# A change to a kernel

A Trainium2 kernel in raw Bass. Each change is traced through the code before it is run; then its result is given, and at the end why.

## The inputs

From the reference program:

~~~python
D_MODEL = 1024
BATCH = 1
SEQ = 512
DEPTH = 2
HEAD_DIM = 64
QBLOCK = 128
N_A = 8
N_B = 8
N_B_KV = 2
WINDOW = 128
N_C = 8
N_IDX = 8
D_IDX = 32
TOPK_MAX = 256
N_D = 8
Q_LORA = 256
KV_LORA = 128
QK_NOPE = 64
QK_ROPE = 32
V_DIM = 64
ROPE_THETA = 10000.0
REL_BUCKETS = 32
REL_MAX_EXACT = 16
REL_MAX_DIST = 128
REL_SLOTS = N_B + N_C
D_FF = 4 * D_MODEL
EPS = 1e-6
EVEN_SIZES = (N_A * HEAD_DIM, N_A * HEAD_DIM, N_A * HEAD_DIM, N_A,
              N_B * HEAD_DIM, N_B_KV * HEAD_DIM, N_B_KV * HEAD_DIM)
EVEN_IN = sum(EVEN_SIZES)
EVEN_OUT = N_A * HEAD_DIM + N_B * HEAD_DIM
ODD_SIZES = (N_C * HEAD_DIM, HEAD_DIM, HEAD_DIM,
             N_IDX * D_IDX, D_IDX, N_IDX,
             Q_LORA, KV_LORA, QK_ROPE)
ODD_IN = sum(ODD_SIZES)
ODD_OUT = N_C * HEAD_DIM + N_D * V_DIM
kernel_name = "hybrid_fox_swa_dsa_mla_trunk"
_drawn_inputs = setup_inputs
def setup_inputs(seed: int = 0) -> dict:
    key = jax.random.key(seed)
    ks = jax.random.split(key, 20)
    NE = (DEPTH + 1) // 2
    NO = DEPTH // 2
    f32 = jnp.float32
    def nrm(k, shape, fan_in):
        return jax.random.normal(k, shape, f32) * (fan_in ** -0.5)
    def gain(k, shape):
        return 1.0 + 0.02 * jax.random.normal(k, shape, f32)
    return {
        "x": jax.random.normal(ks[0], (BATCH, SEQ, D_MODEL), f32),
        "norm_mix_e": gain(ks[1], (NE, D_MODEL)),
        "w_in_e": nrm(ks[2], (NE, D_MODEL, EVEN_IN), D_MODEL),
        "b_forget": 2.0 + 0.5 * jax.random.normal(ks[3], (NE, N_A), f32),
        "sink_logits": 0.5 * jax.random.normal(ks[4], (NE, N_B), f32),
        "w_out_e": nrm(ks[5], (NE, EVEN_OUT, D_MODEL), EVEN_OUT),
        "norm_mix_o": gain(ks[6], (NO, D_MODEL)),
        "w_in_o": nrm(ks[7], (NO, D_MODEL, ODD_IN), D_MODEL),
        "norm_cq": gain(ks[8], (NO, Q_LORA)),
        "norm_ckv": gain(ks[9], (NO, KV_LORA)),
        "w_uq": nrm(ks[10], (NO, Q_LORA, N_D * (QK_NOPE + QK_ROPE)), Q_LORA),
        "w_ukv": nrm(ks[11], (NO, KV_LORA, N_D * (QK_NOPE + V_DIM)), KV_LORA),
        "w_out_o": nrm(ks[12], (NO, ODD_OUT, D_MODEL), ODD_OUT),
        "norm_mlp": gain(ks[13], (DEPTH, D_MODEL)),
        "w_mlp1": nrm(ks[14], (DEPTH, D_MODEL, D_FF), D_MODEL),
        "w_mlp2": nrm(ks[15], (DEPTH, D_FF, D_MODEL), D_FF),
        "rel_bias": 0.5 * jax.random.normal(ks[16], (REL_BUCKETS, REL_SLOTS), f32),
        "norm_final": gain(ks[17], (D_MODEL,)),
    }
def setup_inputs(seed=0):
    import zlib
    import numpy as np
    out = dict(_drawn_inputs(seed))
    spreads = {}
    factors = {'norm_mix_e': 4.436,
     'sink_logits': 8.0,
     'norm_mix_o': 5.97,
     'norm_cq': 8.0,
     'norm_ckv': 8.0,
     'norm_final': 2.868}
    for name, (base, spread) in spreads.items():
        noise = np.random.default_rng([zlib.crc32(name.encode()), seed]).standard_normal(out[name].shape)
        drawn = base * np.exp(spread * noise) if base else spread * noise
        out[name] = __import__('jax').numpy.asarray(drawn.astype(out[name].dtype))
    for name, factor in factors.items():
        out[name] = (out[name] * factor).astype(out[name].dtype)
    return out
~~~

## The kernel

This version passes the check below. Parts that the changes do not touch are left out, as marked.

~~~python
from contextlib import ExitStack
import numpy as np
import concourse.bass as bass
from concourse import mybir
F32 = mybir.dt.float32
F32R = mybir.dt.float32r
BF16 = mybir.dt.bfloat16
ALU = mybir.AluOpType
ACT = mybir.ActivationFunctionType
AX = mybir.AxisListType
P = 128
D = 1024
KT = D // P
S = 512
NQ = S // P
DFF = 4 * D
GROUPS = DFF // D
EPS = 1e-6
NEG = -1e30
TAKEN = -3e38
HD = 64
NH = 8
W = 128
N_IDX, D_IDX = 8, 32
TOPK = min(256, S // 4)
ROUNDS = TOPK // 8
EARLY_ROUNDS = 12
ROPE = 32
Q_LORA, KV_LORA = 256, 128
BUCKETS, MAX_EXACT, MAX_DIST = 32, 16, 128
EVEN_IN, ODD_IN = 2312, 1352
C_LEN, B_LEN = S + P - 1, 2 * W + P - 1
def shape_constants():
    def bucket(n):
        nf = np.float32(max(n, MAX_EXACT)) / np.float32(MAX_EXACT)
        large = MAX_EXACT + int(np.float32(np.log(nf)) / np.float32(np.log(MAX_DIST / MAX_EXACT))
                                * np.float32(BUCKETS - MAX_EXACT))
        return n if n < MAX_EXACT else min(large, BUCKETS - 1)
# ... lines 39 to 60 left out
N_CONST = 14
NORMS = ("mix_e", "mlp0", "mix_o", "cq", "ckv", "mlp1", "final")
NORM_TILES = (KT, KT, KT, 2, 1, KT, KT)
SQ_BEFORE = {k: sum(NORM_TILES[:i]) for i, k in enumerate(NORMS)}
ADD_BEFORE = {k: sum(NORM_TILES[:i]) - i for i, k in enumerate(NORMS)}
XG_BEFORE = {"mix_e": 0, "mlp0": KT, "mix_o": 2 * KT, "mlp1": 3 * KT, "final": 4 * KT}
def slab_plan():
    even = [("fa", 1536)] + [(f"ka{i}", 512 + P * i) for i in range(4)] + [(f"qa{i}", P * i) for i in range(4)] \
        + [(f"va{i}", 1024 + P * i) for i in range(4)] + [("kb", 2056), ("vb", 2184)] \
        + [(f"qb{i}", 1544 + P * i) for i in range(4)]
    odd = [("nar", 896), ("qi0", 640), ("qi1", 768), ("kv", 512), ("cq0", 936), ("cq1", 1064), ("ckv", 1192)] \
        + [(f"qc{i}", P * i) for i in range(4)]
    return even, odd
EVEN, ODD = slab_plan()
# ... lines 75 to 80 left out
N_END = N_MLP1 + 2 * KT * GROUPS
NAR = N_IN1
GAIN = {"mix_e": 0, "mlp0": 8, "mix_o": 16, "mlp1": 24, "final": 32, "cq": 40, "ckv": 42}
N_GAIN = 43
def trunk(nc, x, norm_mix_e, w_in_e, b_forget, sink_logits, w_out_e, norm_mix_o, w_in_o, norm_cq, norm_ckv,
          w_uq, w_ukv, w_out_o, norm_mlp, w_mlp1, w_mlp2, rel_bias, norm_final,
          c_onehot, c_fixed, c_rope, out):
    with ExitStack() as ctx:
        def sb(name, shape, dt=F32):
            return ctx.enter_context(nc.sbuf_tensor(name, shape, dt))
        def sem(name):
            return ctx.enter_context(nc.semaphore(name))
        bank = [ctx.enter_context(nc.psum_tensor(f"bank{i}", [P, 512], F32)) for i in range(8)]
        bias_rows = nc.dram_tensor("bias_rows", (2 * NH, 1024), F32, kind="Internal").ap()
# ... lines 95 to 101 left out
        rstd_q = sb("rstd_q", [P, S])
# ... lines 103 to 105 left out
        tbuf = sb("tbuf", [P, 2, S])
# ... lines 107 to 132 left out
        USIZE = 19456
        ur = sb("ur", [P, USIZE], F32R)
        at = [0]
        def take(words):
            at[0] += words
            assert at[0] <= USIZE, at[0]
            return ur[:, at[0] - words:at[0]]
        def tiles(n, w=S):
            return take(n * w).rearrange("p (n w) -> p n w", n=n)
# ... lines 142 to 158 left out
        qd = (tiles(2), tiles(2))
        kd = (tiles(2), tiles(2))
# ... lines 161 to 168 left out
        SC = {1: (0, 256), 2: (256, 384), 3: (640, 512)}
# ... lines 170 to 247 left out
        dq_taken = sem("dq_taken")
        dq_t = sem("dq_t")
        dq_hi = sem("dq_hi")
        dq_lo = sem("dq_lo")
# ... lines 252 to 259 left out
        class Steps:
            def __init__(self, eng, s):
                self.eng, self.s, self.n = eng, s, 0
            def done(self, ins):
                ins.then_inc(self.s, 1)
                self.n += 1
                return self.n
            def wait(self, n=None):
                self.eng.wait_ge(self.s, self.n if n is None else n)
            def link(self, ins):
                self.done(ins)
                self.wait()
        def weights_of(n):
            def block(w, col, width=P, row=0, rows=D):
                return w[row:row + rows, col:col + width].rearrange("(k p) n -> p k n", p=P)
            if n < N_OUT0:
                name, col = EVEN[n]
                return block(w_in_e[0], col, NH if name == "fa" else P)
            if n < N_MLP0:
                return block(w_out_e[0], P * (n - N_OUT0))
            if N_IN1 <= n < N_OUT1:
                return block(w_in_o[0], ODD[n - N_IN1][1])
            return block(w_out_o[0], P * (n - N_OUT1))
        def raw_count(n):
            extra = 48 if n >= NAR and n % 2 == NAR % 2 else 0
            return 16 * (n // 2 + 1) + extra
        def pj(n):
            return bank[4 + n % 4]
        norms = []
        def units(j):
            if attention(j) == "B":
                return [(0, 0, 0, 130, 0), (1, 0, 130, 258, 130), (2, 1, 0, 258, 388), (3, 2, 0, 258, 646)]
            return [(0, 0, 0, 128, 0), (2, 0, 128, 384, 128), (1, 1, 0, 256, 512), (3, 2, 0, 512, 768)]
        def unit_of(j, blk):
            return [u for u in units(j) if u[0] == blk][0]
        def attention(j):
            return "ABDC"[j // NH]
        def pt_parts(j):
            if attention(j) == "B":
                return [(0, 3, 0, 0, 256), (1, 3, 256, 128, 256), (2, 4, 0, 256, 256), (3, 4, 256, 384, 128)]
            return [(0, 3, 0, 0, 512), (1, 4, 0, 128, 384), (3, 4, 384, 384, 128), (2, 5, 0, 256, 256)]
        def pt_banks(j):
            return [(3, 512), (4, 384)] if attention(j) == "B" else [(3, 512), (4, 512), (5, 256)]
        PT_COL = {3: 0, 4: 512, 5: 1024}
        def pt_before(j):
            return sum(len(pt_banks(i)) for i in range(j))
        def out_tile(j):
            h = j % NH
            return {"A": 0, "B": 4, "C": 0, "D": 4}[attention(j)] + h // 2, 64 * (h % 2)
        def strip_count(j):
            return sum(1 for i in range(j + 1) if attention(i) in "BC" and i % 2 == j % 2)
        def t5_rank(j):
            return sum(1 for i in range(j) if attention(i) in "BC")
        def prep_rank(j):
            return sum(1 for i in range(j) if attention(i) in "ABC")
        def head_steps(first, last):
            return range(first - 3, last)
        block = ctx.enter_context(nc.Block())
        @block.sync
        def _(sp):
            def load_slab(n, src=None):
                if n >= 2:
                    sp.wait_ge(w_hi, n - 1)
                    sp.wait_ge(w_lo, n - 1)
                if n == NAR:
                    w = w_in_o[0]
                    dst = raw[:, n % 2, :].rearrange("p (k n) -> p k n", k=KT)
                    for c0, c1, d0 in ((896, 960, 0), (1320, 1352, 64), (1336, 1352, 96), (1320, 1336, 112)):
                        sp.dma_start(dst[:, :, d0:d0 + c1 - c0],
# ... lines 329 to 349 left out
            def load_mlp(layer, n0):
                with sp.Fori(0, GROUPS) as g:
                    load_mlp_group(layer, n0, g)
            def load_strip(j):
                slot = j % 2
                if attention(j - 2) in "BC":
                    sp.wait_ge(prep_ready, prep_rank(j - 2) + 1)
                if attention(j) == "B":
                    row, off, width, c0 = j % NH, C_LEN, 2 * W, 2
                else:
                    row, off, width, c0 = NH + j % NH, 0, S, 0
                src = bias_rows[row:row + 1, off:off + width + P - 1]
                src = bass.AP(src.tensor, src.offset, [[1, P], [1, width]])
                sp.dma_start(strip_raw[:, slot, c0:c0 + width], src).then_inc(strip_loaded[slot], 16)
# ... lines 364 to 410 left out
        def _(pe):
            mm = nc.tensor.matmul
            def product(dst, lhs, rhs, start=True, stop=True, check=True):
                mm(dst, lhs[0], rhs[0], start=start, stop=False, skip_group_check=not check)
                mm(dst, lhs[0], rhs[1], start=False, stop=False, skip_group_check=not check)
                return mm(dst, lhs[1], rhs[0], start=False, stop=stop, skip_group_check=not check)
            def slab(n, slot, dst, acts, tile_wait=None, width=P):
                pe.wait_ge(w_hi, n + 1)
                pe.wait_ge(w_lo, n + 1)
                for k in range(KT):
                    if tile_wait:
                        tile_wait(k)
                    cols = slice(width * k, width * (k + 1))
                    last = product(dst, (wh[:, slot, cols], wl[:, slot, cols]), (acts[0][:, k, :], acts[1][:, k, :]),
                                   start=k == 0, stop=k == KT - 1)
                last.then_inc(slab_done, 1)
            def sum_squares(norm):
                if norm == "ckv":
                    pe.wait_ge(norm_ready, NORMS.index(norm))
                    pe.wait_ge(sq_ready, SQ_BEFORE[norm] + 1)
                else:
                    pe.wait_ge(sq_added, ADD_BEFORE[norm] + NORM_TILES[NORMS.index(norm)] - 1)
                for a in range(NQ):
                    last = mm(bank[0][:, a:a + 1], sqsum[:, P * a:P * (a + 1)], ones[:, 0:1], start=True, stop=True)
                last.then_inc(sum_ready, 1)
            def spread(norm):
                pe.wait_ge(diag_ready, NORMS.index(norm) + 1)
                mm(bank[0][:, :], ones[:, :], sq[:, 0, :], start=True, stop=True).then_inc(spread_done, 1)
            def turn_values(n, b):
                pe.wait_ge(slab_taken, n + 1)
                for a in range(NQ):
                    last = nc.tensor.transpose(bank[b][:, P * a:P * (a + 1)], tbuf[:, n % 2, P * a:P * (a + 1)],
                                               ident[:, :])
                last.then_inc(vt_ready, 1)
            def mlp_group(n0, H0, norm, g):
                base = n0 + 16 * g
                for s in range(2 * KT):
                    n = base + s
                    pe.wait_ge(slab_taken, n - 3)
                    if s < KT:
                        wait = (lambda k: pe.wait_ge(xg_lo, XG_BEFORE[norm] + k + 1)) if s == 0 else None
                        slab(n, (n0 + s) % 2, pj(n0 + s)[:, :], (xh, xl), wait)
                    else:
                        wait = (lambda k: pe.wait_ge(h_lo, 8 * g + (H0 + k + 1))) if s == KT else None
                        slab(n, (n0 + s) % 2, pj(n0 + s)[:, :], hid, wait)
                    if s == 0 and isinstance(g, int):
# ... lines 457 to 459 left out
            def mlp(n0, H0, norm):
                mlp_group(n0, H0, norm, 0)
                with pe.Fori(1, GROUPS) as g:
                    mlp_group(n0, H0, norm, g)
            def scores(j):
                kind, h, slot = attention(j), j % NH, j % 2
                r = 64 * (h % 2)
                if kind in "ABC":
                    pe.wait_ge(prep_ready, prep_rank(j) + 1)
                if kind == "D":
                    pe.wait_ge(dq_lo, 2 * (h + 1))
                if j == NH:
                    pe.wait_ge(p_lo, len(EVEN))
                if j == 3 * NH:
                    pe.wait_ge(mask_ready, 1)
                if j == 2 * NH:
                    pe.wait_ge(dv_lo, 4)
                for i, (blk, b, col, width, _) in enumerate(units(j)):
                    if i == 0 or units(j)[i - 1][1] != b:
                        if j not in (0, 2 * NH):
                            pe.wait_ge(exp_done, 3 * (j - 1) + b + 1)
                    qs = slice(P * blk, P * (blk + 1))
                    last_in_bank = i + 1 == len(units(j)) or units(j)[i + 1][1] != b
                    if kind == "B":
                        t = h // 2
                        kv = h // 4
                        dst = bank[b][:, col:col + width]
                        c0 = 0 if width == 258 else 128
                        if c0 == 0:
                            mm(dst, flip_r[:, :], strip_h[:, slot, 0:258], start=True, stop=False)
                            mm(dst, flip_r[:, :], strip_l[:, slot, 0:258], start=False, stop=False)
                        else:
                            mm(dst[:, 0:2], flip_r[:, :], strip_h[:, slot, 0:2], start=True, stop=False)
                            mm(dst[:, 0:2], flip_r[:, :], strip_l[:, slot, 0:2], start=False, stop=True)
                            mm(dst[:, 2:130], flip_r[:, :], strip_h[:, slot, 130:258], start=True, stop=False)
                            mm(dst[:, 2:130], flip_r[:, :], strip_l[:, slot, 130:258], start=False, stop=False)
                        k0 = max(blk - 1, 0) * P
                        ks = slice(k0, k0 + width - 2)
                        last = product(dst[:, 2:width], (qb[0][r:r + 64, t, qs], qb[1][r:r + 64, t, qs]),
                                       (kb[0][r:r + 64, kv, ks], kb[1][r:r + 64, kv, ks]), start=False)
                    else:
                        dst = bank[b][:, col:col + width]
                        if kind == "A":
                            t = h // 2
                            mm(dst, fl[:, qs], gf[:, slot, 0:width], start=True, stop=False)
                            product(dst, (qa[0][r:r + 64, t, qs], qa[1][r:r + 64, t, qs]),
                                    (ka[0][r:r + 64, t, 0:width], ka[1][r:r + 64, t, 0:width]), start=False, stop=False)
                            last = mm(dst[:, P * blk:P * (blk + 1)], ident_b[:, :], causal[:, :], start=False, stop=True)
                        elif kind == "D":
                            product(dst, (qd[0][0:96, slot, qs], qd[1][0:96, slot, qs]),
                                    (kd[0][0:96, slot, 0:width], kd[1][0:96, slot, 0:width]), start=True, stop=False)
                            last = mm(dst[:, P * blk:P * (blk + 1)], ident_b[:, :], causal[:, :], start=False, stop=True)
                        else:
                            t = h // 2
                            off = S - width
                            mm(dst, flip_r[:, :], strip_h[:, slot, off:S], start=True, stop=False)
                            mm(dst, flip_r[:, :], strip_l[:, slot, off:S], start=False, stop=False)
                            if blk:
                                c0, w = SC[blk]
                                mm(dst, ident_b[:, :], mask_c[:, c0:c0 + w], start=False, stop=False)
                            last = product(dst, (qc[0][r:r + 64, t, qs], qc[1][r:r + 64, t, qs]),
                                           (kc[0][r:r + 64, 0:width], kc[1][r:r + 64, 0:width]), start=False)
                    if last_in_bank:
                        last.then_inc(scores_ready, 1)
            def turn_probs(j):
                slot = j % 2
                if j == 0:
                    pe.wait_ge(slab_taken, N_OUT0)
                if j == 2 * NH:
                    pe.wait_ge(slab_taken, N_OUT1)
                pe.wait_ge(probs_ready, 4 * (j + 1))
                done = None
                parts = pt_parts(j)
                for i, (kt, b, col, q0, nq) in enumerate(parts):
                    if (i == 0 or parts[i - 1][1] != b):
                        before = [x for x in range(j) if x // (2 * NH) == j // (2 * NH) and any(bb == b for bb, _ in pt_banks(x))]
                        if before:
                            x = before[-1]
                            k = [bb for bb, _ in pt_banks(x)].index(b)
                            pe.wait_ge(pt_lo, pt_before(x) + k + 1)
                    for q in range(q0, q0 + nq, P):
                        blk = q // P
                        _, _, _, width, pcol = unit_of(j, blk)
                        if attention(j) == "B":
                            c = pcol + (2 if kt == blk - 1 or blk == 0 else 130)
                        else:
                            c = pcol + P * kt
                        done = nc.tensor.transpose(bank[b][:, col + q - q0:col + q - q0 + P],
                                                   probs[:, slot, c:c + P], ident[:, :])
                    if i + 1 == len(parts) or parts[i + 1][1] != b:
                        done.then_inc(pt_ready, 1)
            def values(j):
                kind, h = attention(j), j % NH
                if j not in (0, 2 * NH):
                    pe.wait_ge(o_lo, j)
                for i, (kt, b, col, q0, nq) in enumerate(pt_parts(j)):
                    k = [bb for bb, _ in pt_banks(j)].index(b)
                    pe.wait_ge(pt_lo, pt_before(j) + k + 1)
                    pc = PT_COL[b] + col
                    t = h // 2
                    v = {"A": lambda a: va[a][:, kt, P * t:P * (t + 1)],
                         "B": lambda a: vb[a][:, h // 4, P * kt:P * (kt + 1)],
                         "D": lambda a: vd[a][:, kt, P * t:P * (t + 1)],
                         "C": lambda a: vc[a][:, kt, :]}[kind]
                    last = product(bank[6][:, q0:q0 + nq], (v(0), v(1)),
                                   (probT_h[:, pc:pc + nq], probT_l[:, pc:pc + nq]),
                                   start=i == 0, stop=i == 3, check=kind != "B")
                last.then_inc(o_ready, 1)
            def latent_head(h):
                pe.wait_ge(dq_taken, 2 * h) if h else None
                for k in range(2):
                    last = product(bank[7][:, :], (wuq[0][:, k, P * h:P * (h + 1)], wuq[1][:, k, P * h:P * (h + 1)]),
                                   (cq[0][:, k, :], cq[1][:, k, :]), start=k == 0, stop=k == 1)
                last.then_inc(dq_ready, 1)
                pe.wait_ge(dq_taken, 2 * h + 1)
                product(bank[7][0:64, :], (wuk[0][:, HD * h:HD * (h + 1)], wuk[1][:, HD * h:HD * (h + 1)]),
                        ckv).then_inc(dq_ready, 1)
            def heads(first, last):
                for s in head_steps(first, last):
                    if first <= s + 2 < last:
                        scores(s + 2)
                    if first <= s:
                        values(s)
                    if first <= s + 1 < last:
                        turn_probs(s + 1)
                    if first <= s + 3 < last and attention(s + 3) == "D":
                        latent_head((s + 3) % NH)
            def out_projection(n0, first, last):
                for m in range(KT):
                    n = n0 + m
                    if m == 0:
                        pe.wait_ge(pt_lo, pt_before(last))
                        pe.wait_ge(o_lo, last)
                    if m >= 4:
                        pe.wait_ge(slab_taken, n - 3)
                    slab(n, n % 2, pj(n)[:, :], (xh, xl))
            pe.wait_ge(consts_loaded, 16 * N_CONST)
            pe.wait_ge(memsets_done, 1)
            for a in range(NQ):
# ... lines 599 to 612 left out
            for n in range(N_OUT0):
# ... lines 614 to 619 left out
                dst = pj(n)[0:NH, :] if name == "fa" else pj(n)[:, :]
                slab(n, n % 2, dst, (xh, xl), (lambda k: pe.wait_ge(xg_lo, k + 1)) if n == 0 else None, width)
                if n == 0:
                    sum_squares("mix_e")
# ... lines 624 to 636 left out
            for i in range(3):
                n = N_IN1 + i
                pe.wait_ge(slab_taken, n - 3)
                slab(n, n % 2, pj(n)[:, :], (xh, xl), (lambda k: pe.wait_ge(xg_lo, 2 * KT + k + 1)) if i == 0 else None)
                if i == 0:
                    sum_squares("mix_o")
# ... lines 643 to 675 left out
            def turn_latent_values(t):
                pe.wait_ge(dv_taken, t + 1)
                if t >= 2:
                    pe.wait_ge(dv_lo, t - 1)
                for a in range(NQ):
                    last = nc.tensor.transpose(bank[3 * (t % 2)][:, P * a:P * (a + 1)],
                                               tbuf[:, t % 2, P * a:P * (a + 1)], ident[:, :])
                last.then_inc(dvt_ready, 1)
# ... lines 684 to 709 left out
        def _(act):
            def copy(dst, src, scale=1.0):
                return nc.scalar.activation(dst, src, ACT.Copy, scale=scale)
            def split(slot, loaded, free, width=P):
                act.wait_ge(raw_loaded[slot], loaded)
                if free is not None:
                    act.wait_ge(slab_done, free)
                copy(wh[:, slot, 0:KT * width], raw[:, slot, 0:KT * width]).then_inc(w_hi, 1)
            def split_slab(n):
                if n < N_END:
                    split(n % 2, raw_count(n), n - 1 if n >= 2 else None, NH if n == 0 else P)
            def square(norm, m, src, wait=None):
                if wait is not None:
                    act.wait_ge(*wait)
                if m == 0:
                    if NORMS.index(norm):
                        act.wait_ge(sum_ready, NORMS.index(norm))
                    dst = sqsum[:, :]
                else:
                    dst = sq[:, m % 2, :]
                    if m >= 3:
                        act.wait_ge(sq_added, ADD_BEFORE[norm] + m - 2)
                nc.scalar.activation(dst, src, ACT.Square).then_inc(sq_ready, 1)
            def root(norm):
                act.wait_ge(rec_ready, NORMS.index(norm) + 1)
                nc.scalar.activation(fin[:, 2, :], fin[:, 1, :], ACT.Sqrt).then_inc(root_ready, 1)
            def normed_hi(norm, m):
                copy(xh[:, m, :], xT[:, m, :], gain[:, GAIN[norm] + m:GAIN[norm] + m + 1]).then_inc(xg_hi, 1)
            def projected(p, name, n):
# ... lines 739 to 766 left out
                elif name == "kv":
# ... lines 768 to 771 left out
                    for d in range(2):
                        last = copy(vc[0][:, :, HD * d:HD * (d + 1)], b[:, :, HD:P])
                    last.then_inc(p_hi, 1)
                elif name[0:2] == "cq" or name == "ckv":
# ... lines 776 to 784 left out
            def forget_gate(p):
                t0, s0, s1 = tbuf[0:NH, 0, :], sq[0:NH, 0, :], sq[0:NH, 1, :]
                act.wait_ge(fg_in, 1)
                nc.scalar.activation(s1, s0, ACT.Exp).then_inc(fg_out, 1)
                act.wait_ge(fg_in, 2)
                nc.scalar.activation(s1, s0, ACT.Ln).then_inc(fg_out, 1)
                act.wait_ge(fg_in, 3)
                copy(fl[0:NH, :], rstd_q[0:NH, :]).then_inc(p_hi, 1)
            def hidden(n, slot, H):
                act.wait_ge(h32, H + 1)
                copy(hid[0][:, slot, :], sq[:, slot % 2, :]).then_inc(h_hi, 1)
            def mlp_group(n0, H0, g, norm=None):
                for s in range(2 * KT):
                    n = 16 * g + (n0 + s)
# ... lines 799 to 810 left out
            def mlp(n0, H0, norm, following):
                root(norm)
                with act.Fori(0, GROUPS - 1) as g:
                    mlp_group(n0, H0, g)
                mlp_group(n0, H0, GROUPS - 1, following)
            def strip(j):
                slot = j % 2
                width = 258 if attention(j) == "B" else S
                act.wait_ge(strip_loaded[slot], 16 * strip_count(j))
                if attention(j) == "B":
                    act.wait_ge(sink_set, j % NH + 1)
                if attention(j - 2) in "BC":
                    act.wait_ge(scores_ready, 3 * (j - 1))
                copy(strip_h[:, slot, 0:width], strip_raw[:, slot, 0:width]).then_inc(strip_hi_ready, 1)
            def heads(first, last):
                for s in head_steps(first, last):
                    if first <= s + 3 < last and attention(s + 3) in "BC":
                        strip(s + 3)
                    if first <= s:
                        for k, (b, w) in enumerate(pt_banks(s)):
                            act.wait_ge(pt_ready, pt_before(s) + k + 1)
                            if k == 0 and s:
                                act.wait_ge(o_ready, s)
                            copy(probT_h[:, PT_COL[b]:PT_COL[b] + w], bank[b][:, 0:w]).then_inc(pt_hi, 1)
                    if first <= s + 2 < last:
                        j = s + 2
                        slot = j % 2
                        if j >= 2:
                            act.wait_ge(pt_ready, pt_before(j - 1))
                        us = units(j)
                        for i, (blk, b, col, w, pc) in enumerate(us):
                            act.wait_ge(max_ready, 3 * j + b + 1)
                            e = nc.scalar.activation(probs[:, slot, pc:pc + w], bank[b][:, col:col + w], ACT.Exp,
                                                     bias=negmax[:, slot, blk:blk + 1],
                                                     accum_out=expsum[:, slot, blk:blk + 1])
                            if i + 1 == len(us) or us[i + 1][1] != b:
                                e.then_inc(exp_done, 1)
                    if first <= s:
                        tile, r = out_tile(s)
                        act.wait_ge(o_ready, s + 1)
                        copy(xh[r:r + HD, tile, :], bank[6][r:r + HD, :]).then_inc(o_hi, 1)
                    if first <= s + 3 < last and attention(s + 3) == "D":
                        h, slot = (s + 3) % NH, (s + 3) % 2
                        act.wait_ge(dq_t, h + 1)
                        copy(qd[0][0:96, slot, :], tbuf[0:96, 0, :]).then_inc(dq_hi, 1)
                        act.wait_ge(dq_taken, 2 * h + 2)
                        copy(kd[0][0:HD, slot, :], tbuf[0:HD, 1, :]).then_inc(dq_hi, 1)
            def out_projection(n0, norm):
                for m in range(KT):
                    n = n0 + m
                    act.wait_ge(slab_done, n + 1)
                    split_slab(n + 2)
                    square(norm, m, xT[:, m, :], (slab_taken, n + 1))
                for m in range(KT):
                    normed_hi(norm, m)
            act.wait_ge(consts_loaded, 16 * N_CONST)
            act.wait_ge(memsets_done, 1)
            copy(sinks[:, :, 0], sink_in[:, :])
            copy(ident_b[:, :], ident)
# ... lines 870 to 913 left out
            for k in range(2):
                copy(wq4[k][:, :, 0:96], uq4[k])
                copy(wq4[k][:, :, 96:112], uq4[k][:, :, 80:96])
                copy(wq4[k][:, :, 112:128], uq4[k][:, :, 64:80])
            copy(wuk[0].rearrange("p (h c) -> p h c", c=HD), kv3[:, :, 0:HD])
            copy(wuv[0].rearrange("p (h c) -> p h c", c=HD), kv3[:, :, HD:P]).then_inc(low_hi, 1)
            projected(p0 + 1, "qi0", N_IN1 + 1)
            split_slab(N_IN1 + 4)
# ... lines 922 to 962 left out
        def _(pool):
            def sub(dst, a, b):
                return nc.gpsimd.tensor_tensor(dst, a, b, ALU.subtract)
            def split(slot, n, width=P):
                pool.wait_ge(w_hi, n + 1)
                c = slice(0, KT * width)
                sub(wl[:, slot, c], raw[:, slot, c], wh[:, slot, c].bitcast(F32)).then_inc(w_lo, 1)
            def mlp(n0):
                with pool.Fori(0, GROUPS) as g:
                    for s in range(2 * KT):
                        split((n0 + s) % 2, 16 * g + (n0 + s))
            def prepare(j):
                slot, h = j % 2, j % NH
                if attention(j) == "A":
                    if j == 0:
                        pool.wait_ge(p_lo, 1)
                    if j >= 2:
                        pool.wait_ge(scores_ready, 3 * (j - 1))
                    nc.gpsimd.tensor_scalar(gf[:, slot, :], gb.bitcast(F32), hot[:, h:h + 1], None, ALU.mult)\
                        .then_inc(prep_ready, 1)
                elif attention(j) in "BC":
                    width = S
                    if attention(j) == "B":
                        width = 258
                        if h >= 2:
                            pool.wait_ge(prep_ready, prep_rank(j - 2) + 1)
                        nc.gpsimd.tensor_copy(strip_raw[:, slot, 0:2], sinks[:, h, :]).then_inc(sink_set, 1)
                    pool.wait_ge(strip_hi_ready, t5_rank(j) + 1)
                    sub(strip_l[:, slot, 0:width], strip_raw[:, slot, 0:width],
                        strip_h[:, slot, 0:width].bitcast(F32)).then_inc(prep_ready, 1)
            def heads(first, last):
                for s in head_steps(first, last):
                    if first <= s + 3 < last:
                        prepare(s + 3)
                    if first <= s + 3 < last and attention(s + 3) == "D":
                        latent_head(s + 3)
            def latent_head(j):
                h, slot = j % NH, j % 2
                if h:
                    pool.wait_ge(dq_lo, 2 * h)
                else:
                    pool.wait_ge(w_lo, N_OUT1 + 2)
                pool.wait_ge(dq_taken, 2 * h + 1)
                nc.gpsimd.tensor_tensor(tbuf[64:96, 0, :], tbuf[64:96, 0, :], sq[64:96, 0, :], ALU.add).then_inc(dq_t, 1)
                pool.wait_ge(dq_hi, 2 * h + 1)
                pool.wait_ge(dq_t, h + 1)
                sub(qd[1][0:96, slot, :], tbuf[0:96, 0, :], qd[0][0:96, slot, :].bitcast(F32)).then_inc(dq_lo, 1)
                pool.wait_ge(dq_hi, 2 * h + 2)
                sub(kd[1][0:HD, slot, :], tbuf[0:HD, 1, :], kd[0][0:HD, slot, :].bitcast(F32)).then_inc(dq_lo, 1)
            for n in range(N_OUT0 + 2):
                split(n % 2, n, NH if n == 0 else P)
            heads(0, 2 * NH)
            for n in range(N_OUT0 + 2, N_MLP0):
                split(n % 2, n)
            mlp(N_MLP0)
            for n in range(N_IN1, N_IN1 + 4):
                split(n % 2, n)
# ... lines 1020 to 1022 left out
            for k in range(2):
                hi, lo = (wuq[a][:, k, :].rearrange("p (h c) -> p h c", c=P) for a in range(2))
                for d, c in ((slice(0, 96), slice(0, 96)), (slice(96, 112), slice(80, 96)), (slice(112, 128), slice(64, 80))):
                    sub(lo[:, :, d], uq4[k][:, :, c], hi[:, :, d].bitcast(F32))
            for w, c in ((wuk, slice(0, HD)), (wuv, slice(HD, P))):
                hi, lo = (w[a].rearrange("p (h c) -> p h c", c=HD) for a in range(2))
                last = sub(lo, kv3[:, :, c], hi.bitcast(F32))
            last.then_inc(low_lo, 1)
# ... lines 1031 to 1044 left out
        def _(dve):
            v = nc.vector
            own = Steps(dve, step_v)
            def f(ap):
                return ap.bitcast(F32)
            def sub(dst, a, b):
                return v.tensor_tensor(dst, a, f(b), ALU.subtract)
            def token_factors(norm, sums):
                width = {"cq": Q_LORA, "ckv": KV_LORA}.get(norm, D)
                ms, b, y = fin[:, 0, :], fin[:, 1, :], fin[:, 2, :]
                i = NORMS.index(norm) + 1
                dve.wait_ge(sum_ready, i)
                own.link(v.tensor_scalar(ms, sums, 1.0 / width, EPS, ALU.mult, ALU.add))
                v.reciprocal(b, ms).then_inc(rec_ready, 1)
                dve.wait_ge(root_ready, i)
                own.link(v.scalar_tensor_tensor(b, y, -0.5, y, ALU.mult, ALU.mult))
                own.link(v.tensor_tensor(b, b, ms, ALU.mult))
                own.link(v.scalar_tensor_tensor(fin[:, 3, :], b, 1.5, y, ALU.add, ALU.mult))
            def rsqrt(norm, dst, factor=None):
                token_factors(norm, bank[0][:, 0:NQ])
                for a in range(NQ):
                    last = v.tensor_scalar(sq[:, 0, P * a:P * (a + 1)], ident, fin[:, 3, a:a + 1], None, ALU.mult)
                last.then_inc(diag_ready, 1)
                dve.wait_ge(spread_done, NORMS.index(norm) + 1)
                if factor is None:
                    last = v.tensor_copy(dst, bank[0][:, :])
                else:
                    last = v.tensor_tensor(dst, bank[0][:, :], factor, ALU.mult)
                last.then_inc(norm_ready, 1)
                dve.wait_ge(norm_ready, NORMS.index(norm) + 1)
            def take_slab(n, scale=1.0):
                dve.wait_ge(slab_done, n + 1)
                rank = n if n < N_OUT0 else len(EVEN) + n - N_IN1
                if rank >= 3:
                    dve.wait_ge(p_lo, rank - 1)
                v.scalar_tensor_tensor(tbuf[:, n % 2, :], pj(n)[:, :], scale, rstd[:, :], ALU.mult, ALU.mult)\
                    .then_inc(slab_taken, 1)
            def add_squares(norm, m):
                dve.wait_ge(sq_ready, SQ_BEFORE[norm] + m + 1)
                if m > 1:
                    dve.wait_ge(sq_added, ADD_BEFORE[norm] + m - 1)
                v.tensor_tensor(sqsum[:, :], sqsum[:, :], sq[:, m % 2, :], ALU.add).then_inc(sq_added, 1)
            def normed_lo(norm, m):
                T = XG_BEFORE[norm] + m
                dve.wait_ge(xg_hi, T + 1)
                v.scalar_tensor_tensor(xl[:, m, :], xT[:, m, :], gain[:, GAIN[norm] + m:GAIN[norm] + m + 1],
                                       f(xh[:, m, :]), ALU.mult, ALU.subtract).then_inc(xg_lo, 1)
# ... lines 1092 to 1137 left out
            def forget_gate():
                t0, t1, s0, s1, q0 = tbuf[0:NH, 0, :], tbuf[0:NH, 1, :], sq[0:NH, 0, :], sq[0:NH, 1, :], rstd_q[0:NH, :]
                dve.wait_ge(slab_done, 1)
                own.link(v.tensor_tensor(t0, pj(0)[0:NH, :], rstd[0:NH, :], ALU.mult))
                v.tensor_scalar(t0, t0, bfor[:, :], None, ALU.add).then_inc(slab_taken, 1)
                dve.wait_ge(slab_taken, 1)
                v.scalar_tensor_tensor(s0, t0, -1.0, t0, ALU.mult, ALU.min).then_inc(fg_in, 1)
# ... lines 1145 to 1156 left out
            def mlp_group(n0, H0, g, norm=None):
                for s in range(2 * KT):
# ... lines 1159 to 1161 left out
                    if s < KT:
                        H = 8 * g + (H0 + s)
                        t, h = tbuf[:, s % 2, :], sq[:, s % 2, :]
                        v.tensor_tensor(t, ps, rstd[:, :], ALU.mult).then_inc(slab_taken, 1)
                        dve.wait_ge(slab_taken, n + 1)
# ... lines 1167 to 1179 left out
            def mlp(n0, H0, norm, following):
                rsqrt(norm, rstd[:, :])
                with dve.Fori(0, GROUPS - 1) as g:
                    mlp_group(n0, H0, g)
                mlp_group(n0, H0, GROUPS - 1, following)
            def out_projection(n0, norm):
                for m in range(KT):
                    dve.wait_ge(slab_done, n0 + m + 1)
                    v.tensor_tensor(xT[:, m, :], pj(n0 + m)[:, :], xT[:, m, :], ALU.add).then_inc(slab_taken, 1)
                    if m:
                        add_squares(norm, m)
                for m in range(KT):
                    normed_lo(norm, m)
            def maxima(j):
                if j >= 2:
                    dve.wait_ge(exp_done, 3 * (j - 1))
                us = units(j)
                for i, (blk, b, col, w, _) in enumerate(us):
                    dve.wait_ge(scores_ready, 3 * j + b + 1)
                    m = v.reduce_max(negmax[:, j % 2, blk:blk + 1], bank[b][:, col:col + w], AX.X, negate=True)
                    if i + 1 == len(us) or us[i + 1][1] != b:
                        m.then_inc(max_ready, 1)
            def normalise(j):
                dve.wait_ge(exp_done, 3 * (j + 1))
                if j >= 2:
                    dve.wait_ge(probs_ready, 4 * (j - 1))
                v.reciprocal(rsum[:, j % 2, :], expsum[:, j % 2, :]).then_inc(rsum_ready, 1)
                dve.wait_ge(rsum_ready, j + 1)
                for blk, _, _, w, pc in units(j):
                    pr = probs[:, j % 2, pc:pc + w]
                    v.tensor_scalar(pr, pr, rsum[:, j % 2, blk:blk + 1], None, ALU.mult).then_inc(probs_ready, 1)
            def heads(first, last):
                for s in head_steps(first, last):
                    if first <= s:
                        for k, (b, w) in enumerate(pt_banks(s)):
                            dve.wait_ge(pt_hi, pt_before(s) + k + 1)
                            c = slice(PT_COL[b], PT_COL[b] + w)
                            sub(probT_l[:, c], bank[b][:, 0:w], probT_h[:, c]).then_inc(pt_lo, 1)
                    if first <= s + 2 < last:
                        maxima(s + 2)
                    if first <= s + 1 < last:
                        normalise(s + 1)
                    if first <= s:
                        tile, r = out_tile(s)
                        dve.wait_ge(o_hi, s + 1)
                        sub(xl[r:r + HD, tile, :], bank[6][r:r + HD, :], xh[r:r + HD, tile, :]).then_inc(o_lo, 1)
                    if first <= s + 3 < last and attention(s + 3) == "D":
                        latent_head(s + 3)
                    if first == 2 * NH and 0 <= s - first < ROUNDS - EARLY_ROUNDS:
                        top8()
                    if first == 2 * NH and s - first == ROUNDS - EARLY_ROUNDS:
                        v.tensor_scalar(mask_c[:, :], score[:, :], 0.5 * TAKEN, NEG, ALU.is_gt, ALU.mult)\
                            .then_inc(mask_ready, 1)
            def latent_head(j):
                h, slot = j % NH, j % 2
                scale = float((HD + ROPE) ** -0.5)
                if h:
                    dve.wait_ge(dq_lo, 2 * h)
                dve.wait_ge(dq_ready, 2 * h + 1)
                v.scalar_tensor_tensor(tbuf[0:96, 0, :], bank[7][0:96, :], scale, rstd_q[0:96, :], ALU.mult, ALU.mult)
                v.scalar_tensor_tensor(sq[64:96, 0, :], bank[7][96:128, :], scale, rstd_q[96:128, :],
                                       ALU.mult, ALU.mult).then_inc(dq_taken, 1)
                dve.wait_ge(dq_ready, 2 * h + 2)
                v.tensor_tensor(tbuf[0:HD, 1, :], bank[7][0:HD, :], rstd_k[0:HD, :], ALU.mult).then_inc(dq_taken, 1)
            def top8():
                for blk in (1, 2, 3):
                    c0, w = SC[blk]
                    last = v.max(best8[:, blk - 1, :], score[:, c0:c0 + w])
                own.link(last)
                for blk in (1, 2, 3):
                    c0, w = SC[blk]
                    last = v.match_replace(score[:, c0:c0 + w], best8[:, blk - 1, :], score[:, c0:c0 + w], TAKEN)
                own.link(last)
            def rotate(t, dst):
                a, b = sq[64:96, 0, :], sq[64:96, 1, :]
                v.tensor_tensor(a, t[64:96, :], rope[64:96, :], ALU.mult)
                own.link(v.tensor_tensor(b, t[96:128, :], rope[96:128, :], ALU.mult))
                return v.tensor_tensor(dst, a, b, ALU.add)
# ... lines 1258 to 1272 left out
            for n in range(1, len(EVEN) - 4):
                take_slab(n, HD ** -0.5 if EVEN[n][0][0] == "q" else 1.0)
                projected(n - 1, EVEN[n - 1][0], n - 1)
            projected(len(EVEN) - 5, "vb", len(EVEN) - 5)
            dve.wait_ge(slab_done, N_OUT0)
            for n in range(N_OUT0 - 4, N_OUT0):
                take_slab(n, HD ** -0.5)
                if n > N_OUT0 - 4:
                    projected(n - 1, EVEN[n - 1][0], n - 1)
# ... lines 1282 to 1288 left out
            dve.wait_ge(slab_taken, N_IN1 + 1)
            rotate(tbuf[:, N_IN1 % 2, :], kr32).then_inc(kr_rotated, 1)
            for i in (1, 2):
                take_slab(N_IN1 + i)
# ... lines 1293 to 1298 left out
            for i in range(N_IDX):
                for blk in (1, 2, 3):
# ... lines 1301 to 1303 left out
                    if i == 0:
                        e = v.tensor_scalar(score[:, c0:c0 + w], relu[:, c0:c0 + w], wcol, None, ALU.mult)
                    else:
                        dve.wait_ge(idx_added, 3 * (i - 1) + blk)
# ... lines 1308 to 1334 left out
            for t in range(5):
                if t < 4:
                    dve.wait_ge(dv_ready, t + 1)
                    v.tensor_tensor(tbuf[:, t % 2, :], bank[1 + t % 2][:, :], rstd_k[:, :], ALU.mult).then_inc(dv_taken, 1)
                if t:
                    c = slice(P * (t - 1), P * t)
# ... lines 1341 to 1354 left out
_INS = ["x", "norm_mix_e", "w_in_e", "b_forget", "sink_logits", "w_out_e", "norm_mix_o", "w_in_o", "norm_cq",
        "norm_ckv", "w_uq", "w_ukv", "w_out_o", "norm_mlp", "w_mlp1", "w_mlp2", "rel_bias", "norm_final"]
def kernel(**inputs):
# ... lines 1358 to 1363 left out
    for name, a in given.items():
        arrays[f"in_{name}"] = a
        args.append(nc.dram_tensor(f"in_{name}", a.shape, mybir.dt.from_np(a.dtype), kind="ExternalInput").ap())
    out = nc.dram_tensor("out", (1, S, D), F32, kind="ExternalOutput").ap()
# ... lines 1368 to 1371 left out
~~~

## The check

Each version is built for the chip and then run in the instruction-level simulator with its race detector on. The run must end, and the outputs must be finite and agree with the reference within bounds. A version can fail by a data race, a semaphore race, a deadlock, NaN or inf, wrong values, a read of memory that it has not written, or a refusal by the build. The simulator fills memory that was never written with NaN and refuses most reads of bytes that still belong to an earlier tile.

## Change 1, to the kernel above

~~~diff
--- before.py
+++ after.py
@@ -313,7 +313,9 @@
         def prep_rank(j):
             return sum(1 for i in range(j) if attention(i) in "ABC")
         def head_steps(first, last):
-            return range(first - 3, last)
+            return range(first - (4 if attention(first) == "D" else 3), last)
+        def latent(j):
+            return 2 * NH <= j < 3 * NH
         block = ctx.enter_context(nc.Block())
         @block.sync
         def _(sp):
@@ -565,12 +567,14 @@
                                    (probT_h[:, pc:pc + nq], probT_l[:, pc:pc + nq]),
                                    start=i == 0, stop=i == 3, check=kind != "B")
                 last.then_inc(o_ready, 1)
-            def latent_head(h):
-                pe.wait_ge(dq_taken, 2 * h) if h else None
+            def latent_query(h):
+                if h:
+                    pe.wait_ge(dq_taken, 2 * h)
                 for k in range(2):
                     last = product(bank[7][:, :], (wuq[0][:, k, P * h:P * (h + 1)], wuq[1][:, k, P * h:P * (h + 1)]),
                                    (cq[0][:, k, :], cq[1][:, k, :]), start=k == 0, stop=k == 1)
                 last.then_inc(dq_ready, 1)
+            def latent_key(h):
                 pe.wait_ge(dq_taken, 2 * h + 1)
                 product(bank[7][0:64, :], (wuk[0][:, HD * h:HD * (h + 1)], wuk[1][:, HD * h:HD * (h + 1)]),
                         ckv).then_inc(dq_ready, 1)
@@ -578,12 +582,14 @@
                 for s in head_steps(first, last):
                     if first <= s + 2 < last:
                         scores(s + 2)
+                    if latent(s + 4):
+                        latent_query((s + 4) % NH)
                     if first <= s:
                         values(s)
                     if first <= s + 1 < last:
                         turn_probs(s + 1)
-                    if first <= s + 3 < last and attention(s + 3) == "D":
-                        latent_head((s + 3) % NH)
+                    if latent(s + 4):
+                        latent_key((s + 4) % NH)
             def out_projection(n0, first, last):
                 for m in range(KT):
                     n = n0 + m
@@ -832,6 +838,12 @@
                             if k == 0 and s:
                                 act.wait_ge(o_ready, s)
                             copy(probT_h[:, PT_COL[b]:PT_COL[b] + w], bank[b][:, 0:w]).then_inc(pt_hi, 1)
+                    if latent(s + 3):
+                        h, slot = (s + 3) % NH, (s + 3) % 2
+                        act.wait_ge(dq_t, h + 1)
+                        copy(qd[0][0:96, slot, :], tbuf[0:96, 0, :]).then_inc(dq_hi, 1)
+                        act.wait_ge(dq_taken, 2 * h + 2)
+                        copy(kd[0][0:HD, slot, :], tbuf[0:HD, 1, :]).then_inc(dq_hi, 1)
                     if first <= s + 2 < last:
                         j = s + 2
                         slot = j % 2
@@ -849,12 +861,6 @@
                         tile, r = out_tile(s)
                         act.wait_ge(o_ready, s + 1)
                         copy(xh[r:r + HD, tile, :], bank[6][r:r + HD, :]).then_inc(o_hi, 1)
-                    if first <= s + 3 < last and attention(s + 3) == "D":
-                        h, slot = (s + 3) % NH, (s + 3) % 2
-                        act.wait_ge(dq_t, h + 1)
-                        copy(qd[0][0:96, slot, :], tbuf[0:96, 0, :]).then_inc(dq_hi, 1)
-                        act.wait_ge(dq_taken, 2 * h + 2)
-                        copy(kd[0][0:HD, slot, :], tbuf[0:HD, 1, :]).then_inc(dq_hi, 1)
             def out_projection(n0, norm):
                 for m in range(KT):
                     n = n0 + m
@@ -994,16 +1000,20 @@
                 for s in head_steps(first, last):
                     if first <= s + 3 < last:
                         prepare(s + 3)
-                    if first <= s + 3 < last and attention(s + 3) == "D":
-                        latent_head(s + 3)
-            def latent_head(j):
-                h, slot = j % NH, j % 2
+                    if latent(s + 3):
+                        split_latent(s + 3)
+                    if latent(s + 4):
+                        rotate_latent(s + 4)
+            def rotate_latent(j):
+                h = j % NH
                 if h:
                     pool.wait_ge(dq_lo, 2 * h)
                 else:
                     pool.wait_ge(w_lo, N_OUT1 + 2)
                 pool.wait_ge(dq_taken, 2 * h + 1)
                 nc.gpsimd.tensor_tensor(tbuf[64:96, 0, :], tbuf[64:96, 0, :], sq[64:96, 0, :], ALU.add).then_inc(dq_t, 1)
+            def split_latent(j):
+                h, slot = j % NH, j % 2
                 pool.wait_ge(dq_hi, 2 * h + 1)
                 pool.wait_ge(dq_t, h + 1)
                 sub(qd[1][0:96, slot, :], tbuf[0:96, 0, :], qd[0][0:96, slot, :].bitcast(F32)).then_inc(dq_lo, 1)
@@ -1219,26 +1229,32 @@
                         maxima(s + 2)
                     if first <= s + 1 < last:
                         normalise(s + 1)
+                    if latent(s + 4):
+                        take_latent_query(s + 4)
                     if first <= s:
                         tile, r = out_tile(s)
                         dve.wait_ge(o_hi, s + 1)
                         sub(xl[r:r + HD, tile, :], bank[6][r:r + HD, :], xh[r:r + HD, tile, :]).then_inc(o_lo, 1)
-                    if first <= s + 3 < last and attention(s + 3) == "D":
-                        latent_head(s + 3)
-                    if first == 2 * NH and 0 <= s - first < ROUNDS - EARLY_ROUNDS:
+                    if latent(s + 4):
+                        take_latent_key(s + 4)
+                    if first == 2 * NH and 0 <= s + 2 - first < ROUNDS - EARLY_ROUNDS:
                         top8()
-                    if first == 2 * NH and s - first == ROUNDS - EARLY_ROUNDS:
+                    if first == 2 * NH and s + 2 - first == ROUNDS - EARLY_ROUNDS:
                         v.tensor_scalar(mask_c[:, :], score[:, :], 0.5 * TAKEN, NEG, ALU.is_gt, ALU.mult)\
                             .then_inc(mask_ready, 1)
-            def latent_head(j):
-                h, slot = j % NH, j % 2
+            def take_latent_query(j):
+                h = j % NH
                 scale = float((HD + ROPE) ** -0.5)
                 if h:
-                    dve.wait_ge(dq_lo, 2 * h)
+                    dve.wait_ge(dq_lo, 2 * h - 1)
                 dve.wait_ge(dq_ready, 2 * h + 1)
                 v.scalar_tensor_tensor(tbuf[0:96, 0, :], bank[7][0:96, :], scale, rstd_q[0:96, :], ALU.mult, ALU.mult)
                 v.scalar_tensor_tensor(sq[64:96, 0, :], bank[7][96:128, :], scale, rstd_q[96:128, :],
                                        ALU.mult, ALU.mult).then_inc(dq_taken, 1)
+            def take_latent_key(j):
+                h = j % NH
+                if h:
+                    dve.wait_ge(dq_lo, 2 * h)
                 dve.wait_ge(dq_ready, 2 * h + 2)
                 v.tensor_tensor(tbuf[0:HD, 1, :], bank[7][0:HD, :], rstd_k[0:HD, :], ALU.mult).then_inc(dq_taken, 1)
             def top8():
~~~

### Trace

1. The diff, hunk by hunk.
- `head_steps`: one extra leading step when `attention(first) == "D"`. New `latent(j)` is `2 * NH <= j < 3 * NH`.
- PE: `latent_head` splits into `latent_query` and `latent_key` (bank 7, `wuq`, `cq`, `wuk`, `ckv`, `dq_taken`, `dq_ready`).
- PE `heads`: the two calls sit around `values` and `turn_probs`, under `if latent(s + 4)`.
- ACT `heads`: the `qd[0]`/`kd[0]` copies move ahead of the exponentials, under `if latent(s + 3)` (`dq_t`, `dq_taken`, `dq_hi`).
- Pool: `split_latent(s + 3)`, then `rotate_latent(s + 4)` (`tbuf`, `sq`, `dq_lo`, `dq_t`, `w_lo`).
- DVE: `take_latent_query` and `take_latent_key` for s + 4; the first query wait becomes `2 * h - 1`. `top8` and the mask come two steps earlier.

2. Step ranges. The letters of `"ABDC"[j // NH]` give A for 0..7, B for 8..15, D for 16..23 and C for 24..31. `attention(0)` is "A", so the even layer's range is `range(-3, 16)`. A call with first = 16 has `range(12, 32)`. Its first trip, s = 12, reaches j = 16 through `s + 4`, and s = 13 reaches it through `s + 3`.

3. Odd-layer handshake with the new stagger. At s = 12, PE raises `dq_ready` to 1 for the query. DVE takes it (`dq_taken` 1), PE computes the key (`dq_ready` 2), DVE takes that (`dq_taken` 2), and Pool rotates (`dq_t` 1). At s = 13, ACT waits `dq_t` 1 and `dq_taken` 2, then makes `dq_hi` 1 and 2. Pool's `split_latent(16)` makes `dq_lo` 1 and 2. DVE's query for h = 1 waits `dq_lo` 1, its key waits `dq_lo` 2, and Pool's next rotation waits `dq_lo` 2. The split comes before that rotation in Pool's program, so the last wait can be met.

4. Does the weaker wait `dq_lo >= 2 * h - 1` overwrite a live value? The query take writes `tbuf[0:96, 0]` and `sq[64:96, 0]`. The readers of the old `tbuf` query are Pool's rotation, ACT's query copy and Pool's query subtraction. Pool waits `dq_hi` 2h - 1 (previous head) before the subtraction that brings `dq_lo` to 2h - 1. The old `sq` is read by the rotation, whose `dq_t` the same subtraction waits for. The key slot `tbuf[0:HD, 1]` has its own wait of 2h. Those two buffers are protected.

5. Slots of `qd` and `kd` in a middle trip, s = 15. ACT writes head 18 into slot 0 while scores for head 16 may have read it. The removed ACT position came after `act.wait_ge(max_ready, ...)` for j = s + 2; the new position precedes it. Is the slot's reader, `scores(16)`, ordered? At s = 15 ACT has already passed step 14's `max_ready` waits for j = 16, through 3 * 16 + 3. DVE raises those only after `scores_ready` of the same banks, so the product reads of slot 0 are complete. That suspicion closes on `act.wait_ge(max_ready, 3 * j + b + 1)` one trip earlier.

6. Mask timing. TOPK is 128, ROUNDS is 16, and `ROUNDS - EARLY_ROUNDS` is 4. The new condition runs `top8` at s = 14..17 and the mask at s = 18, four rounds as before. `scores(24)` is issued at s = 22 and waits for `mask_ready`. The count is intact, and `first == 2 * NH` keeps all of it out of the even layer.

7. Is the new `latent` guard equally confined? The old guards read `first <= s + 3 < last and attention(s + 3) == "D"`. With first = 0 and last = 16 no j below 16 is D, so nothing latent ran. The new guards, `if latent(s + 4)` and `if latent(s + 3)`, test neither `first` nor `last`. The printed Pool program calls `heads(0, 2 * NH)`. There, at s = 11, s + 4 = 15 is false. At s = 12, s + 4 = 16 is true, and it stays true at s = 13, 14 and 15 (17, 18, 19). `latent(s + 3)` is true at s = 13, 14 and 15.

8. Pool in the even layer, by hand. Before `heads(0, 2 * NH)` it has run `for n in range(N_OUT0 + 2)`, so `w_lo` is N_OUT0 + 2. At s = 12 it executes `prepare(15)`, skips `split_latent(15)`, then enters `rotate_latent(16)`. There h = 16 % 8 = 0, so it meets `pool.wait_ge(w_lo, N_OUT1 + 2)`.

9. Can another engine raise `w_lo`? The printed increment is Pool's own `sub(wl...).then_inc(w_lo, 1)` inside `split`. The splits that would bring it to N_OUT1 + 2 stand after this wait in Pool's program: slabs N_OUT0 + 2 up to N_MLP0, the whole first MLP, then N_IN1 onward. `N_OUT1` follows `N_IN1` in `weights_of`, far above N_OUT0. Pool waits for increments that only its own later instructions make.

10. The other engines at the same trips. PE at s = 12 issues `latent_query(0)` with no wait, since h is 0. It reads the places of `wuq` and `cq` before the odd layer fills them, because the `wuq` preparation follows the N_IN1 splits. DVE takes bank 7 with `rstd_q[0:96, :]`. The visible even-layer use of that buffer is `rstd_q[0:NH, :]`, so lanes 8..95 may be unwritten; any fill is in omitted lines.
At s = 13 ACT reaches `act.wait_ge(dq_t, 1)`. The only increment of `dq_t` sits behind Pool's blocked wait. DVE at s = 13 waits `dq_lo` 1, also behind Pool. No engine that could free Pool makes progress.

11. Does the early PE read preempt the hang with a never-written report? `ur` is 19456 words. Nine of the odd tensors printed by use (`qd`, `kd`, `cq`, `ckv`, `qc`, `wuq`, `wuk`, `wuv`, `vd`) are roughly 21500 words if all lie in `ur`, so storage is probably reused from even buffers. The bytes would then hold stale finite data. The omitted allocation lines leave this open, and an unwritten `rstd_q` read stays a possible earlier symptom. Bank 7's previous slab use is ordered by PE's `slab_taken` wait for N_OUT0 in `turn_probs(0)`, so no race shows there.

12. Weighing. The odd-layer schedule itself traces cleanly. The unguarded `latent` calls in the even layer are certain on every schedule and stop Pool on a semaphore only it can raise, with ACT, DVE and then PE stopping behind it. A read of unwritten lanes is possible beforehand but depends on omitted lines. The forecast is a deadlock at even-layer step s = 12.

Verdict before the run: it deadlocks (chance of passing: 3 in 100).

### Result

The version read memory that it had not written, or went out of bounds.

~~~text
RuntimeError: Attempt to read data for sbuf tensor rstd_q (id: 13) accessed memory that's partially uninitialized
~~~

## Trying a fix

Steps 7 and 10 found it: the `latent` guards ignore `first`, so in the even layer at s = 12 DVE's `take_latent_query(16)` reads `rstd_q[0:96, :]`, the named tensor. All seven guards on four engines need confining to the call with `first == 2 * NH`.

~~~diff
--- before.py
+++ after.py
@@ -315,6 +315,6 @@
         def head_steps(first, last):
             return range(first - (4 if attention(first) == "D" else 3), last)
-        def latent(j):
-            return 2 * NH <= j < 3 * NH
+        def latent(first, j):
+            return first == 2 * NH and first <= j < first + NH
         block = ctx.enter_context(nc.Block())
         @block.sync
@@ -583,5 +583,5 @@
                     if first <= s + 2 < last:
                         scores(s + 2)
-                    if latent(s + 4):
+                    if latent(first, s + 4):
                         latent_query((s + 4) % NH)
                     if first <= s:
@@ -589,5 +589,5 @@
                     if first <= s + 1 < last:
                         turn_probs(s + 1)
-                    if latent(s + 4):
+                    if latent(first, s + 4):
                         latent_key((s + 4) % NH)
             def out_projection(n0, first, last):
@@ -839,5 +839,5 @@
                                 act.wait_ge(o_ready, s)
                             copy(probT_h[:, PT_COL[b]:PT_COL[b] + w], bank[b][:, 0:w]).then_inc(pt_hi, 1)
-                    if latent(s + 3):
+                    if latent(first, s + 3):
                         h, slot = (s + 3) % NH, (s + 3) % 2
                         act.wait_ge(dq_t, h + 1)
@@ -1001,7 +1001,7 @@
                     if first <= s + 3 < last:
                         prepare(s + 3)
-                    if latent(s + 3):
+                    if latent(first, s + 3):
                         split_latent(s + 3)
-                    if latent(s + 4):
+                    if latent(first, s + 4):
                         rotate_latent(s + 4)
             def rotate_latent(j):
@@ -1230,5 +1230,5 @@
                     if first <= s + 1 < last:
                         normalise(s + 1)
-                    if latent(s + 4):
+                    if latent(first, s + 4):
                         take_latent_query(s + 4)
                     if first <= s:
@@ -1236,5 +1236,5 @@
                         dve.wait_ge(o_hi, s + 1)
                         sub(xl[r:r + HD, tile, :], bank[6][r:r + HD, :], xh[r:r + HD, tile, :]).then_inc(o_lo, 1)
-                    if latent(s + 4):
+                    if latent(first, s + 4):
                         take_latent_key(s + 4)
                     if first == 2 * NH and 0 <= s + 2 - first < ROUNDS - EARLY_ROUNDS:
~~~

With `first` = 0 every guard is false, so the even layer issues no latent work. With `first` = 16 each engine still handles heads 16 to 23 once, keeping every semaphore total. The earlier split and mask in the odd layer have not yet run; their waits form no cycle by hand. The remaining risk is storage shared through left-out allocation lines, such as `mask_c` being written two steps sooner, which seems small. Chance of passing: 87 in 100.

The patched version passed the check.

The pass confirms that confining all seven guards removes the read, and that the odd-layer stagger with its earlier mask passes this check; the patched version was not run on a chip. The patch cures the fault, adds no wait and gives up no part of the change. No run tested one guard alone. Testing `first` and `last` at each call would be another place to mend.

## Why change 1 failed

The deciding rule is the checker's: an instruction such as DVE's `scalar_tensor_tensor` may not read bytes that nothing has written. Before the change, `first <= s + 3 < last and attention(s + 3) == "D"` kept all latent work out of the even call.

A chip would be harmed as well (not run). Pool's `pool.wait_ge(w_lo, N_OUT1 + 2)` at s = 12 needs increments that Pool itself issues only later, so by the code the kernel would hang whatever the unwritten lanes held.

The trace in hindsight. Steps 7 to 9 found the leaking guards and step 10 the reader. Steps 11 and 12 allowed that the read could come before the hang, but left it open whether the lanes were unwritten, and so forecast the hang.

The printed order puts the read first. It needs only `dve.wait_ge(dq_ready, 2 * h + 1)` with h = 0, and PE's `latent_query(0)` supplies that without waiting for Pool's blocked rotation; the `prep_ready` count that `scores(14)` needs just before it was raised by Pool in an earlier step. The hang shows only when nothing can run. That the lanes were empty was likely from printed lines: the full width of `rstd_q` serves the latent query, and `"cq"` is fourth in `NORMS`, after `"mlp0"` and `"mix_o"`, so its factors come after the even heads.

The hang of step 9 is a real second fault by the code, with the same source; in the patched version the even call no longer reaches that wait.

To carry over. When a guard inside a routine shared by two layers loses its `first`/`last` bounds, run the last trips of the other layer's call. If work leaks in, rank an unwritten read that can issue at once above a hang that shows only when every engine has stopped.
